# A change to a kernel

A Trainium2 kernel in raw Bass. Each change is traced through the code before it is run; then its result is given, and at the end why.

## The inputs

From the reference program:

~~~python
D_MODEL = 2048
BATCH = 1
SEQ = 256
DEPTH = 1
HEAD_DIM = 64
D_MIX = D_MODEL
N_MIX_HEADS = D_MIX // HEAD_DIM
N_CONV_GROUPS = N_MIX_HEADS // 4
N_FOX_HEADS = (N_MIX_HEADS - N_CONV_GROUPS) // 2
N_NSA_HEADS = N_MIX_HEADS - N_CONV_GROUPS - N_FOX_HEADS
NSA_GROUP = 4
N_NSA_KV = N_NSA_HEADS // NSA_GROUP
D_FOX = N_FOX_HEADS * HEAD_DIM
D_NSA = N_NSA_HEADS * HEAD_DIM
D_NSA_KV = N_NSA_KV * HEAD_DIM
D_CONV = N_CONV_GROUPS * HEAD_DIM
IN_SPLITS = (D_FOX, D_FOX, D_FOX, N_FOX_HEADS,
             D_NSA, D_NSA_KV, D_NSA_KV, D_NSA_KV, D_NSA_KV, D_NSA_KV, D_NSA_KV, 3 * N_NSA_HEADS,
             D_CONV, D_CONV)
D_IN = sum(IN_SPLITS)
D_FF = 4 * D_MODEL
Q_BLOCK = 128
CMP_LEN = 32
CMP_STRIDE = 16
SEL_LEN = 64
N_SEL = 16
WINDOW = 512
CONV_WIDTH = 31
N_BUCKETS = 32
MAX_DISTANCE = 128
EPS = 1e-6
NEG = -1e30
BIG = 1e9
kernel_name = "hybrid_fox_nsa_conformer_adaln_trunk"
_drawn_inputs = setup_inputs
def setup_inputs(seed: int = 0) -> dict:
    key = jax.random.key(seed)
    ks = jax.random.split(key, 24)
    n = jax.random.normal
    f32 = jnp.float32
    L, Dh = CMP_LEN, HEAD_DIM
    return {
        "x": n(ks[0], (BATCH, SEQ, D_MODEL), f32),
        "c": n(ks[1], (BATCH, D_MODEL), f32),
        "w_mod": n(ks[2], (DEPTH, D_MODEL, 6 * D_MODEL), f32) * (0.5 * D_MODEL ** -0.5),
        "b_mod": n(ks[3], (DEPTH, 6 * D_MODEL), f32) * 0.02,
        "norm1_g": 1.0 + 0.05 * n(ks[4], (DEPTH, D_MODEL), f32),
        "w_in": n(ks[5], (DEPTH, D_MODEL, D_IN), f32) * D_MODEL ** -0.5,
        "b_f": jax.random.uniform(ks[6], (DEPTH, N_FOX_HEADS), f32, 3.0, 6.0),
        "w_cmp_k": n(ks[7], (DEPTH, L, Dh, Dh), f32) * (L * Dh) ** -0.5,
        "w_cmp_v": n(ks[8], (DEPTH, L, Dh, Dh), f32) * (L * Dh) ** -0.5,
        "pos_cmp": n(ks[9], (DEPTH, L, Dh), f32) * 0.5,
        "conv_w": n(ks[10], (DEPTH, CONV_WIDTH, D_CONV), f32) * CONV_WIDTH ** -0.5,
        "conv_b": n(ks[11], (DEPTH, D_CONV), f32) * 0.02,
        "conv_ln_g": 1.0 + 0.05 * n(ks[12], (DEPTH, D_CONV), f32),
        "conv_ln_b": n(ks[13], (DEPTH, D_CONV), f32) * 0.02,
        "w_out": n(ks[14], (DEPTH, D_MIX, D_MODEL), f32) * D_MIX ** -0.5,
        "norm2_g": 1.0 + 0.05 * n(ks[15], (DEPTH, D_MODEL), f32),
        "w_mlp1": n(ks[16], (DEPTH, D_MODEL, D_FF), f32) * D_MODEL ** -0.5,
        "w_mlp2": n(ks[17], (DEPTH, D_FF, D_MODEL), f32) * D_FF ** -0.5,
        "rel_bias": n(ks[18], (N_BUCKETS, N_NSA_HEADS), f32) * 0.5,
        "final_g": 1.0 + 0.05 * n(ks[19], (D_MODEL,), f32),
    }
def setup_inputs(seed=0):
    import zlib
    import numpy as np
    out = dict(_drawn_inputs(seed))
    spreads = {}
    factors = {'norm1_g': 6.885,
     'b_f': 4.004,
     'conv_b': 29.718,
     'conv_ln_g': 24.863,
     'conv_ln_b': 62.929,
     'rel_bias': 2.702,
     'norm2_g': 4.973,
     'pos_cmp': 3.029}
    for name, (base, spread) in spreads.items():
        noise = np.random.default_rng([zlib.crc32(name.encode()), seed]).standard_normal(out[name].shape)
        drawn = base * np.exp(spread * noise) if base else spread * noise
        out[name] = __import__('jax').numpy.asarray(drawn.astype(out[name].dtype))
    for name, factor in factors.items():
        out[name] = (out[name] * factor).astype(out[name].dtype)
    return out
~~~

## The kernel

This version passes the check below. Parts that the changes do not touch are left out, as marked.

~~~python
import math
from contextlib import ExitStack
import numpy as np
import concourse.bass as bass
from concourse import mybir
P = 128
D = 2048
S = 256
TT = S // P
KT = D // P
FF = 4 * D
HD = 64
NFOX = 12
NNSA = 12
NKV = 3
NCMP = 15
NCMP0 = 7
CMP_STRIDE = 16
CMP_LEN = 32
CONV_W = 31
CT = 4
D_CONV = CT * P
GW = 512
TAIL = 176
NB = 32
NEG = -1e30
EPS = 1e-6
QUARTERS = 4
HALVES = 8
N_IN = 11
G_OUT = N_IN
G_MLP = G_OUT + 4
N_GROUPS = G_MLP + 8 * QUARTERS
VCOLS = 2 * GW + TAIL
COL_F = 1152
COL_G = COL_F + NFOX
BPAD = 384
CONV_STEPS = CONV_W
assert CONV_W == 4 * (22 - 14) - 1
SUMS = 4 + 8
UNITS = 2 * N_IN
UNIT_HALVES = 4
HALF_K = KT // 2
SECTIONS = ["sh1", "sc1", "sh2", "g1", "sc2", "g2"]
SECTION_ACC = [0, 1, 0, 1, 0, 0]
MOD_FIRST = KT
MOD_AT = list(range(KT)) + list(range(20, 28))
MOD_IN = len(MOD_AT)
MOD_HEADS = [a for a in range(36) if a not in (9, 10, 11, 12, 13, 16)]
MOD_OUT = [4, 3, 3, 0]
assert MOD_FIRST + MOD_IN + len(MOD_HEADS) + sum(MOD_OUT) == 5 * KT
def view(ap, dims, shift=0):
    return bass.AP(ap.tensor, ap.offset + shift, [list(ap.ap[0])] + [list(d) for d in dims])
def build(nc, x_d, c_d, wmod_d, bmod_d, n1_d, n2_d, fg_d, main_d, tail_d, bf_d, wck_d, wcv_d, pos_d,
          convw_d, convb_d, lng_d, lnb_d, rel_d, onehot_d, out_d):
    f32, f32r = mybir.dt.float32, mybir.dt.float32r
    ALU, ACT, AX = mybir.AluOpType, mybir.ActivationFunctionType, mybir.AxisListType
    bias_scratch = nc.dram_tensor("bias_scratch", (NNSA, BPAD), f32, kind="Internal").ap()
    ctx = ExitStack()
    with ctx:
        def sb(name, shape, dt=f32, where=ctx):
            return where.enter_context(nc.sbuf_tensor(name, shape, dt))
        def sem(name):
            return ctx.enter_context(nc.semaphore(name))
        raw = [sb(f"raw{i}", [P, 4 * GW]) for i in range(4)]
        w_hi = [sb(f"w_hi{i}", [P, 2 * GW], f32r) for i in range(4)]
        w_lo = [sb(f"w_lo{i}", [P, 2 * GW], f32r) for i in range(4)]
        mod_raw = [sb(f"mod_raw{i}", [P, D]) for i in range(2)]
        acc = [sb(f"acc{i}", [P, D]) for i in range(2)]
        ident = sb("ident", [P, P])
        ones = sb("ones", [P, P])
        ones_conv = sb("ones_conv", [P, P])
        tri = sb("tri", [P, P])
        causal = sb("causal", [P, S])
        neg_id = sb("neg_id", [P, NFOX])
        neg_id_r = sb("neg_id_r", [P, NFOX], f32r)
        seen = sb("seen", [P, 1])
        c_col = sb("c_col", [P, KT])
        c_tmp = sb("c_tmp", [P, KT])
        c_act = sb("c_act", [P, KT])
        n1 = sb("n1", [P, KT])
        n2 = sb("n2", [P, KT])
        scale_h = sb("scale_h", [P, KT])
        shift_h = sb("shift_h", [P, KT])
        shift2 = sb("shift2", [P, KT])
        ssq = sb("ssq", [P, 3, TT, 4])
        mean_sq = sb("mean_sq", [P, TT])
        root = sb("root", [P, TT])
        rstd = sb("rstd", [P, TT])
        newton = sb("newton", [P, TT])
        bf_b = sb("bf_b", [P, NFOX])
        convw = sb("convw", [P, CT, CONV_W])
        convb = sb("convb", [P, CT])
        table = sb("table", [P, 3])
        lng = sb("lng", [P, CT])
        lnb = sb("lnb", [P, CT])
        pos_t = sb("pos_t", [P, CMP_LEN])
        rel_t = sb("rel_t", [NB, NNSA])
# ... lines 99 to 115 left out
        bias_p = sb("bias_p", [NNSA, BPAD], f32, phase)
        gap = sb("gap", [P, 24 * S + TT * VCOLS + CT * (CONV_W - 1 + S) + CT * S - (3 * D + S + BPAD)], f32, phase)
        xn_t = sb("xn_t", [P, KT, S], f32, phase)
        h_f = [sb(f"h_f{i}", [P, 2 * S], f32, phase) for i in range(2)]
# ... lines 120 to 122 left out
        val = sb("val", [P, TT, VCOLS], f32, phase)
        conv_in = sb("conv_in", [P, CT, CONV_W - 1 + S], f32, phase)
        conv_y = sb("conv_y", [P, CT, S], f32, phase)
        k_swap = sb("k_swap", [P, 3, S], f32, phase)
        score = [sb(f"score{i}", [P, 3 * P], f32, phase) for i in range(3)]
# ... lines 128 to 155 left out
        y_out = [raw[i] for i in range(4)]
        conv_p = [mix[:, i, 0:CT * S].rearrange("p (k t) -> p k t", k=CT) for i in range(TT)]
        p_cmp_t = z_t[:, 18:21, :]
        p_cmp = z_t[:, 0:3, :].rearrange("p k t -> p (k t)").rearrange("p (t h n) -> p t h n", t=TT, h=NNSA)
        s_cmp = z_t[:, 3:5, :].rearrange("p k t -> p (k t)")[:, 0:TT * NNSA * 16]\
            .rearrange("p (t h n) -> p t h n", t=TT, h=NNSA)
        var_b, root_b, inv_b, newton_b = (conv_in[:, i, 0:S] for i in range(4))
        pair = [ctx.enter_context(nc.psum_tensor(f"pair{i}", [P, 2 * GW], f32)) for i in range(2)]
        aux = [ctx.enter_context(nc.psum_tensor(f"aux{i}", [P, GW], f32)) for i in range(4)]
# ... lines 165 to 204 left out
        gate_row = sem("gate_row")
        conv_tap = sem("conv_tap")
        conv_sem = sem("conv_sem")
        ln_ps = sem("ln_ps")
        ln_root = sem("ln_root")
# ... lines 210 to 245 left out
        N_SMALL = 12
        def block_half(tensor, j, width):
            return tensor[(j // 2) % 4][:, (j % 2) * 2 * width:(j % 2 + 1) * 2 * width]
        def result_of(g, bank):
            by_feature = bank[:, :].rearrange("p (k t) -> p k t", k=4)
            if g == 0:
                return conv_in[:, :, CONV_W - 1:], by_feature
            if g == 1:
                return conv_y[:, :, :], by_feature
            if g < 8:
                return z_t[:, 4 * (g - 2):4 * (g - 1), :], by_feature
            at, width = {8: (2 * GW, TAIL), 9: (0, GW), 10: (GW, GW)}[g]
            return val[:, :, at:at + width], bank[:, :].rearrange("p (t n) -> p t n", t=TT)[:, :, 0:width]
        def final_part(i):
            return i // 2, slice(i % 2 * (D // 2), (i % 2 + 1) * (D // 2))
        QUERIES = (2, 3, 4)
        H_AT = [(9, 2), (9, 3), (10, 0), (10, 1)]
        block = ctx.enter_context(nc.Block())
        @block.sync
        def _(sp):
            def weights(g, q, source=None, tail=False):
                if isinstance(g, int) and g == 0:
                    sp.wait_ge(mod_step, MOD_FIRST - 4 + q + 2)
                else:
                    sp.wait_ge(lo_done, (g - 1) * 8 + 2 * q + 2)
                if source is None:
                    source = main_d[g * 4 + q, :, :]
                sp.dma_start(raw[q][:, 0:4 * (TAIL if tail else GW)], source).then_inc(raw_full[q], 16)
            def modulation(m, slot):
                if not (isinstance(m, int) and m < MOD_FIRST + 2):
                    sp.wait_ge(mod_step, m)
                sp.dma_start(mod_raw[slot][:, :], wmod_d[m, :, :]).then_inc(mod_full[slot], 16)
            for m in range(4):
                sp.dma_start(raw[m][:, :], wmod_d[m, :, :]).then_inc(raw_full[m], 16)
            def first_modulation(i):
                for r in range(4):
                    sp.wait_ge(mod_step, i * 4 + (r - 2))
                    sp.dma_start(raw[r][:, :], wmod_d[i * 4 + r, :, :]).then_inc(raw_full[r], 16)
            for tt in range(TT):
                sp.dma_start(x_a[:, tt, :], x_d[tt * P:(tt + 1) * P, :]).then_inc(x_in, 16)
            with sp.Fori(1, MOD_FIRST // 4) as i:
                first_modulation(i)
            m = MOD_FIRST
            for n in range(4 * N_IN):
                half, g = divmod(n // 2, N_IN)
                q = 2 * half + n % 2
                weights(n // 4, n % 4, tail_d[q, :, :] if g == 8 else main_d[g * 4 + q, :, :], g == 8)
                if n in MOD_AT:
                    modulation(m, m % 2)
                    m += 1
            for n in range(len(MOD_HEADS) + MOD_OUT[0]):
                modulation(m, m % 2)
                m += 1
                if n in (8, 12, 16, 20):
                    weights(G_OUT, n // 4 - 2)
            sp.wait_ge(mix_ready, 8)
            for tt in range(TT):
                sp.dma_start(x2[:, tt, :], x_d[tt * P:(tt + 1) * P, :]).then_inc(x2_in, 16)
            for i in range(1, 4):
                for q in range(4):
                    weights(G_OUT + i, q)
                    if q < MOD_OUT[i]:
                        modulation(m, m % 2)
                        m += 1
            def mlp_loads(q):
                for i in range(8):
                    for r in range(4):
                        weights(q * 8 + (G_MLP + i), r)
                        if i < 4 and r == 1:
                            modulation(q * 4 + (5 * KT + i), i % 2)
            mlp_loads(0)
            sp.wait_ge(evac_dve, 4)
            sp.dma_start(acc[1][:, :], fg_d.to_broadcast([P, D])).then_inc(fg_in, 16)
            with sp.Fori(1, QUARTERS) as q:
                mlp_loads(q)
            for i in range(4):
                tt, half = i // 2, i % 2
                sp.wait_ge(y_ok_act if i % 2 else y_ok, i // 2 + 1)
                sp.dma_start(out_d[tt * P:(tt + 1) * P, half * D // 2:(half + 1) * D // 2],
                             y_out[i][:, 0:D // 2]).then_inc(y_out_s, 16)
            sp.wait_ge(y_out_s, 4 * 16)
        @block.gpsimd
        def _(pool):
            n = 0
            def step(ins):
                nonlocal n
                ins.then_inc(pool_c, 1)
                n += 1
                pool.wait_ge(pool_c, n)
            step(nc.gpsimd.memset(ident[:, :], 0.0))
# ... lines 336 to 360 left out
        def _(act):
            A = nc.scalar.activation
            loads = [(c_col[:, :], c_d), (n1[:, :], n1_d), (n2[:, :], n2_d),
                     (rel_t[:, :], rel_d), (onehot[:, :], onehot_d),
                     (bf_b[:, :], bf_d.to_broadcast([P, NFOX])), (convw[:, :, :], convw_d),
                     (convb[:, :], convb_d), (lng[:, :], lng_d), (lnb[:, :], lnb_d),
                     (pos_t[0:HD, :], pos_d), (pos_t[HD:P, :], pos_d)]
            for dst, src in loads:
                act.dma_start(dst, src).then_inc(small_in, 16)
            assert len(loads) == N_SMALL
            act.wait_ge(small_in, 16 * N_SMALL)
            A(c_tmp[:, :], c_col[:, :], ACT.Sigmoid).then_inc(c_sig, 1)
            def sqrt_table(n):
                act.wait_ge(c_sig, 1)
                A(table[:, n:n + 1], c_tmp[:, 0:1], ACT.Sqrt)
# ... lines 376 to 385 left out
            for tt in range(TT):
                A(x_a[:, tt, :], x_a[:, tt, :], ACT.Copy, scale=rstd[:, tt:tt + 1]).then_inc(xn_ok, 1)
            act.wait_ge(bias_ps, 1)
            act.wait_ge(consts, 1)
            A(bias_p[:, P - 1:P - 1 + S], aux[3][0:NNSA, 0:S], ACT.Copy).then_inc(bias_row, 1)
            act.wait_ge(bias_row, 1)
            act.dma_start(bias_scratch[:, :], bias_p[:, :]).then_inc(bias_out, 16)
            for b in range(KT // 2):
                act.wait_ge(xt_ps, b + 1)
                A(xn_t[:, 2 * b:2 * b + 2, :], aux[b % 2][:, :].rearrange("p (k t) -> p k t", k=2),
                  ACT.Copy).then_inc(xt_ok, 1)
            def weight_hi(g, j, width=GW, first=False):
                act.wait_ge(raw_full[j // 2], (g + (1 + MOD_FIRST // 4)) * 16)
                if not (first and j < 4):
                    act.wait_ge(pe_half, g * 8 + j - 3)
                A(w_hi[j % 4][:, 0:2 * width], block_half(raw, j, width), ACT.Copy).then_inc(hi_done, 1)
            def scale_shift(b):
                if b >= 2:
                    act.wait_ge(h_ready, b - 1)
                for k in (2 * b, 2 * b + 1):
                    A(h_f[b % 2][:, (k % 2) * S:(k % 2 + 1) * S], xn_t[:, k, :], ACT.Identity,
                      bias=shift_h[:, k:k + 1], scale=scale_h[:, k:k + 1]).then_inc(h_ok, 1)
            for j in range(2):
                weight_hi(0, j, first=True)
            act.wait_ge(col_ok, 2)
            for b in range(HALF_K // 2):
                scale_shift(b)
                if b < 2:
                    weight_hi(0, 2 + b, first=True)
            def evacuate(g):
                act.wait_ge(pe_half, UNIT_HALVES * (g + 1))
                dst, src = result_of(g, pair[g % 2])
                A(dst, src, ACT.Copy, scale=HD ** -0.5 if g in QUERIES else 1.0).then_inc(evac_act, 1)
            act.wait_ge(bias_out, 16)
            for u in range(UNITS):
                for j in range(UNIT_HALVES):
                    if j == 2 and 1 <= u <= N_IN:
                        evacuate(u - 1)
                    if u == 13 and j == 3:
                        act.wait_ge(evac_add, 2)
                        A(conv_y[:, :, :], conv_y[:, :, :], ACT.Sigmoid).then_inc(conv_sig, 1)
                    tap = UNIT_HALVES * (u - 14) + j - 1
                    if tap >= 0:
                        act.wait_ge(conv_sem, max(1, tap - 1))
                        for ct in range(CT):
                            dst = conv_y[:, ct, :] if tap == 0 else conv_p[tap % 2][:, ct, :]
                            last = A(dst, conv_in[:, ct, tap:tap + S], ACT.Copy if tap else ACT.Identity,
                                     scale=convw[:, ct, tap:tap + 1], bias=0.0 if tap else convb[:, ct:ct + 1])
                        last.then_inc(conv_tap, 1)
                    if (u, j) in H_AT:
                        if (u, j) == H_AT[0]:
                            act.wait_ge(col_ok, 4)
                        scale_shift(HALF_K // 2 + H_AT.index((u, j)))
                    if u:
                        weight_hi(u // 2, u % 2 * UNIT_HALVES + j, TAIL if u % N_IN == 8 else GW)
                    if u == 21 and j == 0:
                        act.wait_ge(evac_add, 9)
                        A(gate[:, :, :], val[:, :, COL_G:COL_G + 3 * NNSA], ACT.Sigmoid)\
                            .then_inc(gate_ok, 1)
                        act.wait_ge(lf_in, 1)
                        A(lf[1][:, :, :], lf[1][:, :, :], ACT.Exp, scale=-1.0).then_inc(lf_exp, 1)
            act.wait_ge(pe_half, 8 * N_IN)
            act.wait_ge(bias_out, 16)
            diag = bass.AP(bias_scratch.tensor, bias_scratch.offset, [[1, P], [BPAD, NNSA], [1, S]])
            act.dma_start(bias_t[:, :, :], diag).then_inc(bias_in, 16)
            for h in range(2):
                act.dma_start(wck[h * HD:(h + 1) * HD, :, :], wck_d[h, :, :, :]).then_inc(cmp_w_in, 16)
                act.dma_start(wcv[h * HD:(h + 1) * HD, :, :], wcv_d[h, :, :, :]).then_inc(cmp_w_in, 16)
            def conv_norm(part):
                if part == 0:
                    act.wait_ge(ln_var, 1)
                    A(root_b, var_b, ACT.Sqrt).then_inc(ln_root, 1)
                else:
                    act.wait_ge(ln_y, 1)
                    A(conv_in[:, :, 0:S], conv_y[:, :, :], ACT.Sigmoid).then_inc(ln_sig, 1)
            def attend(a):
                if a < 36:
                    sign = 1.0 if a < NFOX else -1.0
                    act.wait_ge(s_biased, a + 1)
                    A(score[a % 3][:, 0:P], score[a % 3][:, 0:P], ACT.Exp, scale=sign,
                      bias=neg_max[:, 2 * a:2 * a + 1], accum_out=row_sum[:, 2 * a:2 * a + 1])
                    A(score[a % 3][:, P:3 * P], score[a % 3][:, P:3 * P], ACT.Exp, scale=sign,
                      bias=neg_max[:, 2 * a + 1:2 * a + 2], accum_out=row_sum[:, 2 * a + 1:2 * a + 2])\
                        .then_inc(p_ready, 1)
                b = a - 2
                if 0 <= b < 36:
                    act.wait_ge(t_ready, b + 1)
                    if b >= 2:
# ... lines 474 to 491 left out
            for b in range(8):
                if b < 6:
                    act.wait_ge(mt_ps, b + 1)
                    A(act_hi[:, 2 * b:2 * b + 2, :], aux[b % 2][:, :].rearrange("p (k t) -> p k t", k=2),
                      ACT.Copy).then_inc(mt_hi, 1)
                else:
                    if b == 6:
                        act.wait_ge(mt_ps, 6)
                    A(act_hi[:, 2 * b:2 * b + 2, :], conv_y[:, 2 * (b - 6):2 * (b - 6) + 2, :],
                      ACT.Copy).then_inc(mt_hi, 1)
            def squares(n, cg, sums, junk):
                act.wait_ge(x2_sum, sums)
                for tt in range(TT):
                    A(junk[tt][:, cg * GW:(cg + 1) * GW], x2[:, tt, cg * GW:(cg + 1) * GW], ACT.Square,
                      accum_out=ssq[:, n, tt, cg:cg + 1]).then_inc(act_sq, 1)
# ... lines 507 to 531 left out
            def mlp_quarter(q, first=False, final=False):
                for i in range(8):
                    g = q * 8 + (G_MLP + i)
                    for j in range(HALVES):
                        if j == 4 and 1 <= i <= 4:
                            act.wait_ge(pe_half, g * 8)
                            if not (first and i == 1):
                                act.wait_ge(u_ready, q * 4 + (i - 1))
                            A(relu[:, :], pair[i % 2][:, :], ACT.Relu).then_inc(evac_act, 1)
                        if j == 7 and final and i >= 5:
                            squares(2, i - 5, SUMS - 4 + (i - 4), mod_raw)
                        if j == 4 and final and i == 4:
                            act.wait_ge(pe_mod, 8)
                            for cg in range(4):
                                A(acc[0][:, cg * GW:(cg + 1) * GW], aux[cg][:, :], ACT.Copy)\
                                    .then_inc(gate_row, 1)
                        if not (first and i == 0 and j < 4):
                            weight_hi(g, j)
            mlp_quarter(0, first=True)
# ... lines 551 to 563 left out
        def _(pe):
            mm = nc.tensor.matmul
            def transposed_group(g, par, ready, reach, halves=HALVES, k0=0):
                for j in range(halves):
                    if ready is not None:
                        pe.wait_ge(ready, reach(j))
                    pe.wait_ge(lo_done, g * halves + (j + 1))
# ... lines 571 to 583 left out
            def straight_group(g, par, a_hi, a_lo, ready, reach, width=GW, halves=HALVES, k0=0):
                for j in range(halves):
                    if ready is not None:
                        pe.wait_ge(ready, reach(j))
                    pe.wait_ge(lo_done, g * halves + (j + 1))
# ... lines 589 to 600 left out
            def columns(a, bank, at, tiles=range(KT)):
                for k in tiles:
                    last = mm(bank[:, at + k:at + k + 1], acc[a][:, k * P:(k + 1) * P], ones[:, 0:1],
                              start=True, stop=True)
                last.then_inc(pe_mod, 1)
            def rows(a, banks):
                for cg in range(4):
                    last = mm(banks[cg], ones[:, :], acc[a][:, cg * GW:(cg + 1) * GW], start=True, stop=True)
                last.then_inc(pe_mod, 1)
# ... lines 610 to 627 left out
            def unit(u, par, half, group=straight_group, width=GW, ready=False):
                h_at = (h_ready, lambda j: half * UNIT_HALVES + j + 1) if ready else (None, None)
                extra = dict(halves=UNIT_HALVES, k0=half * HALF_K)
                if group is straight_group:
                    extra["width"] = width
                group(u, par, *([] if group is transposed_group else [act_hi, act_lo]), *h_at, **extra)
            unit(0, 0, 0, transposed_group, ready=True)
            unit(1, 1, 0, transposed_group)
# ... lines 636 to 639 left out
            for u in range(8, N_IN):
# ... lines 641 to 645 left out
                pe.wait_ge(evac_act, u - 1)
                unit(u, u % 2, 0, width=TAIL if u == 8 else GW)
            for u in (N_IN, N_IN + 1):
                pe.wait_ge(evac_act, u - 1)
# ... lines 650 to 669 left out
            def key_of(a, base):
                if a < NFOX:
                    return z_t[base:base + HD, 12 + a // 2, :]
                n = (a - NFOX) // NNSA * NKV + (a - NFOX) % NNSA // 4
                if n % 2 == a % 2:
                    return z_t[base:base + HD, 21 + n // 2, :]
                return k_swap[base:base + HD, n // 2, :]
# ... lines 677 to 695 left out
            def transposes(a):
                pe.wait_ge(p_ready, a + 1)
                if a == 0:
                    pe.wait_ge(evac_add, N_IN)
                if a >= 2:
                    pe.wait_ge(t_act, a - 1)
                for n in range(3):
                    last = nc.tensor.transpose(t_bank[a % 2][:, n * P:(n + 1) * P],
                                               score[a % 3][:, n * P:(n + 1) * P], ident[:, :])
                last.then_inc(t_ready, 1)
            def outputs(a):
                pe.wait_ge(t_act, a + 1)
                unit, r = a // 4, a % 4
                if r == 0 and unit >= 2:
                    pe.wait_ge(o_used, unit - 1)
                at = a * HD if a < NFOX else NFOX * HD + ((a - NFOX) // NNSA * NKV + (a - NFOX) % NNSA // 4) * HD
                out = [o_bank[unit % 2][:, (tt * 4 + r) * HD:(tt * 4 + r + 1) * HD] for tt in range(TT)]
                pt = prob_t[a % 2]
                mm(out[0], pt[:, 0:P], val[:, 0, at:at + HD], start=True, stop=True)
                mm(out[1], pt[:, P:2 * P], val[:, 0, at:at + HD], start=True, stop=False)
                mm(out[1], pt[:, 2 * P:3 * P], val[:, 1, at:at + HD], start=False, stop=True).then_inc(o_ready, 1)
            for a in range(36 + 3):
                if a == 2:
                    pe.wait_ge(conv_sem, CONV_STEPS)
                    for ct in range(CT):
                        last = mm(aux[3][:, 0:S], ones_conv[:, :], conv_y[:, ct, :], start=ct == 0,
                                  stop=ct == CT - 1)
                    last.then_inc(ln_ps, 1)
                if a == 5:
                    pe.wait_ge(ln_sq, 1)
                    for ct in range(CT):
                        last = mm(aux[3][:, S:2 * S], ones_conv[:, :], conv_in[:, ct, 0:S], start=ct == 0,
                                  stop=ct == CT - 1)
                    last.then_inc(ln_ps, 1)
                if a == 14:
# ... lines 731 to 804 left out
            for b in range(KT // 2):
                pe.wait_ge(xn_ok, TT + (TT if b < 4 else 2 * TT))
                if b >= 2:
                    pe.wait_ge(h_ok, 2 * (KT // 2 + b - 1))
# ... lines 809 to 814 left out
            def mlp_up(q):
                with pe.Fori(0, 2) as i:
                    for par in range(2):
                        pe.wait_ge(evac_dve, q * 4 + (3 + par))
                        pe.wait_ge(evac_act, q * 4 + i * 2 + (N_IN - 1 + par))
                        transposed_group(q * 8 + i * 2 + (G_MLP + par), (1 + par) % 2, h2_ready, lambda j: j + 1)
            def mlp_down(q, i, par):
                pe.wait_ge(evac_act, q * 4 + (N_IN + 3 + par))
                pe.wait_ge(evac_dve, q * 4 + i + 3)
                straight_group(q * 8 + i + (G_MLP + 4), (1 + par) % 2, u_hi, u_lo, u_ready,
                               lambda j: q * 4 + (j // 2 + 1))
# ... lines 826 to 836 left out
        def _(dve):
            v = nc.vector
            TS, TTn, STT = v.tensor_scalar, v.tensor_tensor, v.scalar_tensor_tensor
            chain = [0]
            def link(ins):
                ins.then_inc(dve_c, 1)
                chain[0] += 1
                dve.wait_ge(dve_c, chain[0])
            def weight_lo(g, j, width=GW):
                dve.wait_ge(hi_done, g * 8 + (j + 1))
                TTn(w_lo[j % 4][:, 0:2 * width], block_half(raw, j, width),
                    w_hi[j % 4][:, 0:2 * width].bitcast(f32), ALU.subtract).then_inc(lo_done, 1)
            def early_modulation(m, src, full, arrivals):
                half, section, n = m // KT, m // 8 % 2, m % 8
                dve.wait_ge(full, arrivals)
                if half == 0 and n == 0:
                    dve.wait_ge(acc_init[section], 16)
                out = acc[section][:, half * (D // 2):(half + 1) * (D // 2)]
                dve.wait_ge(mod_step, m + 1)
                STT(out, src[:, 0:D // 2], c_act[:, 2 * n:2 * n + 1], out, ALU.mult, ALU.add).then_inc(mod_mid, 1)
                dve.wait_ge(mod_mid, m + 1)
                STT(out, src[:, D // 2:D], c_act[:, 2 * n + 1:2 * n + 2], out, ALU.mult, ALU.add)\
                    .then_inc(mod_step, 1)
            def modulation(m, k, section, src, full, arrivals, first=False):
                dve.wait_ge(full, arrivals)
                if first:
                    dve.wait_ge(acc_init[section], 16)
                dve.wait_ge(mod_step, m + 1)
                out = acc[SECTION_ACC[section]][:, :]
                STT(out, src[:, :], c_act[:, bass.ds(k, 1)], out, ALU.mult, ALU.add).then_inc(mod_step, 1)
            def later_modulation(m):
                n = m - MOD_FIRST
                modulation(m, m % KT, m // KT, mod_raw[n % 2], mod_full[n % 2], 16 * (n // 2 + 1), m % KT == 0)
            def inverse_rms(n):
                dve.wait_ge(act_sq, 4 * TT * (n + 1))
                link(v.tensor_reduce(newton[:, :], ssq[:, n, :, :], AX.X, ALU.add))
                TS(mean_sq[:, :], newton[:, :], 1.0 / D, EPS, ALU.mult, ALU.add).then_inc(dve_ms, 1)
                dve.wait_ge(act_root, n + 1)
                link(v.reciprocal(rstd[:, :], root[:, :]))
                link(TTn(newton[:, :], rstd[:, :], rstd[:, :], ALU.mult))
                link(TTn(newton[:, :], newton[:, :], mean_sq[:, :], ALU.mult))
                link(TS(newton[:, :], newton[:, :], -0.5, 1.5, ALU.mult, ALU.add))
                TTn(rstd[:, :], rstd[:, :], newton[:, :], ALU.mult).then_inc(rstd_ok, 1)
            dve.wait_ge(c_sig, 1)
            TTn(c_act[:, :], c_tmp[:, :], c_col[:, :], ALU.mult).then_inc(mod_step, 1)
            for m in range(MOD_FIRST):
                if m == 10:
                    inverse_rms(0)
                early_modulation(m, raw[m % 4], raw_full[m % 4], 16 * (m // 4 + 1))
            first_tiles, last_tiles = slice(0, HALF_K), slice(HALF_K, KT)
            def scale_shift(tiles):
                shift, scale = (slice(at + tiles.start, at + tiles.stop) for at in (0, KT))
                v.tensor_copy(shift_h[:, tiles], aux[2][:, shift]).then_inc(col_ok, 1)
                STT(scale_h[:, tiles], aux[2][:, scale], 1.0, n1[:, tiles], ALU.add, ALU.mult).then_inc(col_ok, 1)
            for j in range(2):
                weight_lo(0, j)
            dve.wait_ge(pe_mod, 2)
            scale_shift(first_tiles)
            def split_h(n, source, ready, pairs=range(KT // 2)):
                for b in pairs:
                    dve.wait_ge(h_ok, KT * n + 2 * b + 2)
                    src = source[b % 2][:, :].rearrange("p (k t) -> p k t", k=2)
                    v.tensor_copy(act_hi[:, 2 * b:2 * b + 2, :], src).then_inc(h_hi, 1)
                    dve.wait_ge(h_hi, KT // 2 * n + b + 1)
                    TTn(act_lo[:, 2 * b:2 * b + 2, :], src, act_hi[:, 2 * b:2 * b + 2, :].bitcast(f32),
                        ALU.subtract).then_inc(ready, 1)
            def add_tap(tap):
                if tap < 0:
                    dve.wait_ge(conv_sig, 1)
                    TTn(conv_in[:, :, CONV_W - 1:], conv_in[:, :, CONV_W - 1:], conv_y[:, :, :], ALU.mult)\
                        .then_inc(conv_sem, 1)
                elif tap > 0:
                    dve.wait_ge(conv_tap, tap + 1)
                    dve.wait_ge(conv_sem, tap)
                    TTn(conv_y[:, :, :], conv_y[:, :, :], conv_p[tap % 2], ALU.add).then_inc(conv_sem, 1)
            def add_result(u):
                dve.wait_ge(pe_half, UNIT_HALVES * (u + 1))
                dve.wait_ge(evac_act, u - N_IN + 1)
                dst, src = result_of(u - N_IN, pair[u % 2])
                if u - N_IN in QUERIES:
                    STT(dst, src, HD ** -0.5, dst, ALU.mult, ALU.add).then_inc(evac_add, 1)
                else:
                    TTn(dst, dst, src, ALU.add).then_inc(evac_add, 1)
            for b in range(HALF_K // 2):
                split_h(0, h_f, h_ready, [b])
                if b < 2:
                    weight_lo(0, 2 + b)
            dve.wait_ge(bias_out, 16)
            link(v.memset(conv_in[:, :, 0:CONV_W - 1], 0.0))
            m = MOD_FIRST
            for u in range(UNITS):
                for j in range(UNIT_HALVES):
                    if j == 2 and u > N_IN:
                        add_result(u - 1)
                    if (u, j) == (14, 0):
                        add_tap(-1)
                    if u:
                        weight_lo(u // 2, u % 2 * UNIT_HALVES + j, TAIL if u % N_IN == 8 else GW)
                    if UNIT_HALVES * (u - 14) + j - 1 > 0:
                        add_tap(UNIT_HALVES * (u - 14) + j - 1)
                    if j % 2 and 2 * u + j // 2 in MOD_AT:
                        i = m - MOD_FIRST
                        if m < 2 * KT:
                            early_modulation(m, mod_raw[i % 2], mod_full[i % 2], 16 * (i // 2 + 1))
                        else:
                            later_modulation(m)
                        m += 1
                    if (u, j) == (9, 1):
                        dve.wait_ge(pe_mod, 4)
                        scale_shift(last_tiles)
                    if (u, j) in H_AT:
                        b = HALF_K // 2 + H_AT.index((u, j))
                        split_h(0, h_f, h_ready, [b])
                    if u == 20 and j == 3:
                        dve.wait_ge(evac_add, 9)
                        link(TTn(lf[0][:, :, :], val[:, :, COL_F:COL_F + NFOX],
                                 view(bf_b[:, :], [[0, TT], [1, NFOX]]), ALU.add))
                        STT(lf[1][:, :, :], lf[0][:, :, :], -1.0, lf[0][:, :, :], ALU.mult, ALU.max)\
                            .then_inc(lf_in, 1)
                    if u == 21 and j == 2:
                        e, r, r2, s = (lf[i][:, :, :] for i in (1, 2, 3, 4))
                        dve.wait_ge(lf_exp, 1)
                        link(TS(r, e, 2.0, None, ALU.add))
                        link(v.reciprocal(r, r))
                        link(TTn(r, r, e, ALU.mult))
                        link(TTn(r2, r, r, ALU.mult))
                        link(TS(s, r2, 1.0 / 15, None, ALU.mult))
                        for odd in (13, 11, 9, 7, 5, 3):
                            link(STT(s, s, 1.0 / odd, r2, ALU.add, ALU.mult))
                        link(STT(s, s, 1.0, r, ALU.add, ALU.mult))
                        link(TS(lf[0][:, :, :], lf[0][:, :, :], 0.0, None, ALU.min))
                        STT(log_f[:, :, :], s, -2.0, lf[0][:, :, :], ALU.mult, ALU.add).then_inc(lf_ok, 1)
                    if u == 21 and j == 3:
                        dve.wait_ge(gate_ok, 1)
# ... lines 971 to 981 left out
            def bias_of(h, tt):
                n = (tt + 1) * P
                return view(bias_t[:, h, :], [[-1, n]], n - 1)
            def cmp_bias(tt, count):
                at = S - 1 - (CMP_LEN - 1) if tt else P - 1 - (CMP_LEN - 1)
                return view(bias_t[:, :, :], [[S, NNSA], [-CMP_STRIDE, count]], at)
            def compress_inputs(n):
                dve.wait_ge(evac_add, 8)
                dst, tokens, blocks = ((0, 0, 16), (1, 16, 15))[n]
                for odd in range(2):
                    src = z_t[odd * HD:(odd + 1) * HD, 18:21, :]
                    pos = view(pos_t[odd * HD:(odd + 1) * HD, :], [[0, 3], [0, blocks], [1, 16]], 16 * dst)
                    out = view(cmp_in[dst * HD:(dst + 1) * HD, odd:odd + 1, :],
                               [[2 * S, 3], [16, blocks], [1, 16]])
                    last = TTn(out, view(src, [[S, 3], [16, blocks], [1, 16]], tokens), pos, ALU.add)
                last.then_inc(cmp_x, 1)
            def outputs(unit):
# ... lines 999 to 1001 left out
                if a >= NFOX:
# ... lines 1003 to 1007 left out
                    at = NFOX * HD + h * HD
                else:
                    at = a * HD
                r = view(row_r[:, :], [[1, TT], [2, 4], [0, HD]], 2 * a)
                out = view(mix[:, :, :], [[(NFOX + NNSA) * HD, TT], [HD, 4], [1, HD]], at)
                bank = view(o_bank[unit % 2], [[4 * HD, TT], [HD, 4], [1, HD]])
                if a < 24:
                    TTn(out, bank, r, ALU.mult).then_inc(o_used, 1)
                else:
                    t = view(add_t[:, :], [[4 * HD, TT], [HD, 4], [1, HD]])
                    TTn(t, bank, r, ALU.mult).then_inc(o_used, 1)
                    dve.wait_ge(o_used, unit + 1)
                    link(TTn(out, out, t, ALU.add))
            for a in range(36 + 5):
                if a < 36:
# ... lines 1023 to 1026 left out
                    if a < NFOX:
                        for tt, (at, n) in enumerate(((0, P), (P, S))):
                            biased = STT(sc[:, at:at + n], ps[:, at:at + n], f_q[:, tt, a:a + 1],
                                         causal[:, S - n:S], ALU.add, ALU.add)
                        link(biased)
                        for tt, (at, n) in enumerate(((0, P), (P, S))):
                            last = v.tensor_reduce(neg_max[:, 2 * a + tt:2 * a + tt + 1], sc[:, at:at + n],
                                                   AX.X, ALU.max, negate=True)
                    else:
                        if a == NFOX:
                            dve.wait_ge(bias_in, 16)
                        h = (a - NFOX) % NNSA
                        for tt, (at, n) in enumerate(((0, P), (P, S))):
                            last = v.tensor_tensor_reduce(
                                out=sc[:, at:at + n], in0=ps[:, at:at + n], in1=bias_of(h, tt), scale=-1.0,
                                scalar=3e38, op0=ALU.add, op1=ALU.min,
                                accum_out=neg_max[:, 2 * a + tt:2 * a + tt + 1])
                    last.then_inc(s_biased, 1)
# ... lines 1045 to 1047 left out
                if a >= 5 and (a - 5) % 4 == 3:
                    outputs((a - 5) // 4)
                if a in MOD_HEADS:
                    later_modulation(m)
                    m += 1
# ... lines 1053 to 1055 left out
                if a == 2:
                    dve.wait_ge(ln_ps, 1)
                    link(TTn(conv_y[:, :, :], conv_y[:, :, :], view(aux[3][:, 0:S], [[0, CT], [1, S]]),
                             ALU.subtract))
                    TTn(conv_in[:, :, 0:S], conv_y[:, :, :], conv_y[:, :, :], ALU.mult).then_inc(ln_sq, 1)
                if a in (12, 13):
                    dve.wait_ge(pe_half, 8 * N_IN)
                    compress_inputs(a - 12)
                if a == 6:
                    dve.wait_ge(ln_ps, 2)
                    TS(var_b, aux[3][:, S:2 * S], EPS, None, ALU.add).then_inc(ln_var, 1)
                if a == 9:
                    dve.wait_ge(ln_root, 1)
                    link(v.reciprocal(inv_b, root_b))
                    link(TTn(newton_b, inv_b, inv_b, ALU.mult))
                    link(TTn(newton_b, newton_b, var_b, ALU.mult))
                    link(TS(newton_b, newton_b, -0.5, 1.5, ALU.mult, ALU.add))
                    link(TTn(inv_b, inv_b, newton_b, ALU.mult))
                if a == 10:
                    link(TTn(conv_y[:, :, :], conv_y[:, :, :], view(conv_in[:, 2, 0:S], [[0, CT], [1, S]]),
                             ALU.mult))
                if a == 11:
                    for ct in range(CT):
                        last = TS(conv_y[:, ct, :], conv_y[:, ct, :], lng[:, ct:ct + 1], lnb[:, ct:ct + 1],
                                  ALU.mult, ALU.add)
                    last.then_inc(ln_y, 1)
                if a == 16:
                    dve.wait_ge(ln_sig, 1)
                    link(TTn(conv_y[:, :, :], conv_y[:, :, :], conv_in[:, :, 0:S], ALU.mult))
                if a == 15:
                    v.memset(v_cmp[:, :, :], 0.0)
# ... lines 1087 to 1105 left out
                if a == 23:
                    dve.wait_ge(cmp_ps, 3)
                    for tt, count in enumerate((NCMP0, NCMP)):
                        last = TTn(s_cmp[:, tt, :, 0:count],
                                   view(aux[3][:, :], [[16, NNSA], [1, count]], tt * NNSA * 16),
                                   cmp_bias(tt, count), ALU.add)
                    last.then_inc(cmp_sb, 1)
                    dve.wait_ge(cmp_sb, 4)
                    flat = s_cmp[:, :, :, :].rearrange("p t h n -> p (t h) n")
                    link(v.tensor_reduce(cmp_m[:, :], flat, AX.X, ALU.max))
                    TTn(flat, flat, view(cmp_m[:, :], [[1, TT * NNSA], [0, 16]]), ALU.subtract).then_inc(cmp_x, 1)
                if a == 27:
                    dve.wait_ge(cmp_exp, 1)
                    probs = view(p_cmp[:, :, :, :], [[32, TT * NNSA], [1, 16]])
                    link(v.tensor_reduce(cmp_m[:, :], probs, AX.X, ALU.add))
                    link(v.reciprocal(cmp_r[:, :], cmp_m[:, :]))
                    r3 = cmp_r[:, :].rearrange("p (t h) -> p t h", t=TT)
# ... lines 1123 to 1148 left out
            def gated(bank3, row, cols, done):
                gate3 = view(row[:, cols], [[0, TT], [1, GW]])
                if done:
                    dve.wait_ge(x2_sum, done)
                TTn(upd3, bank3, gate3, ALU.mult).then_inc(evac_dve, 1)
            upd3 = upd[:, :].rearrange("p (t n) -> p t n", t=TT)
            bank3 = [pair[i][:, :].rearrange("p (t n) -> p t n", t=TT) for i in range(2)]
            def out_residual(i):
                dve.wait_ge(pe_half, 8 * (G_OUT + i + 1))
                if i == 0:
                    dve.wait_ge(x2_in, 16 * TT)
                    dve.wait_ge(gate_row, 4)
                cols = slice(i * GW, (i + 1) * GW)
                gated(bank3[(1 + i) % 2], acc[1], cols, i)
                dve.wait_ge(evac_dve, i + 1)
                TTn(x2[:, :, cols], x2[:, :, cols], upd3, ALU.add).then_inc(x2_sum, 1)
            m = MOD_FIRST + MOD_IN + len(MOD_HEADS)
            for i in range(4):
# ... lines 1167 to 1178 left out
            dve.wait_ge(pe_mod, 7)
            STT(scale_h[:, :], aux[2][:, KT:2 * KT], 1.0, n2[:, :], ALU.add, ALU.mult).then_inc(col_ok, 1)
            inverse_rms(1)
            dve.wait_ge(rstd_ok, 2)
# ... lines 1183 to 1186 left out
            def square(q, i):
                tiles = slice(4 * i, 4 * i + 4)
                r3 = relu[:, :].rearrange("p (k t) -> p k t", k=4)
                dve.wait_ge(evac_act, q * 4 + (N_IN + i + 1))
                TTn(relu[:, :], relu[:, :], relu[:, :], ALU.mult).then_inc(u_step, 1)
                dve.wait_ge(u_step, q * 8 + (2 * i + 1))
                v.tensor_copy(u_hi[:, tiles, :], r3).then_inc(u_step, 1)
                dve.wait_ge(u_step, q * 8 + (2 * i + 2))
                TTn(u_lo[:, tiles, :], r3, u_hi[:, tiles, :].bitcast(f32), ALU.subtract).then_inc(u_ready, 1)
            def down_sum(q, cg, first=False):
                cols = slice(cg * GW, (cg + 1) * GW)
                dve.wait_ge(pe_half, q * 64 + 8 * (G_MLP + 4 + cg + 1))
                if first:
                    v.tensor_copy(y[:, :, cols], bank3[(1 + cg) % 2]).then_inc(evac_dve, 1)
                else:
                    dve.wait_ge(evac_dve, q * 4 + (cg + 1))
                    TTn(y[:, :, cols], y[:, :, cols], bank3[(1 + cg) % 2], ALU.add).then_inc(evac_dve, 1)
            def gate_y():
                dve.wait_ge(gate_row, 8)
                dve.wait_ge(evac_dve, 4 + 4 * (QUARTERS - 1))
                for cg in range(4):
                    cols = slice(cg * GW, (cg + 1) * GW)
                    link(TTn(y[:, :, cols], y[:, :, cols], view(acc[0][:, cols], [[0, TT], [1, GW]]), ALU.mult))
                    TTn(x2[:, :, cols], x2[:, :, cols], y[:, :, cols], ALU.add).then_inc(x2_sum, 1)
                    yield
            def down_last(cg):
                cols = slice(cg * GW, (cg + 1) * GW)
                done = 4 * QUARTERS + cg + 1
                dve.wait_ge(pe_half, 8 * (N_GROUPS - 4 + cg + 1))
                gated(bank3[(1 + cg) % 2], acc[0], cols, 8 + cg)
                dve.wait_ge(evac_dve, done)
                TTn(x2[:, :, cols], x2[:, :, cols], upd3, ALU.add).then_inc(x2_sum, 1)
                dve.wait_ge(x2_sum, 8 + cg + 1)
                TTn(y[:, :, cols], x2[:, :, cols], view(acc[1][:, cols], [[0, TT], [1, GW]]), ALU.mult)\
                    .then_inc(y_gain, 1)
# ... lines 1222 to 1254 left out
def t5_one_hot():
    n = np.arange(S)
    exact = NB // 2
    nf = np.maximum(n, 1).astype(np.float32)
    large = exact + (np.log(nf / np.float32(exact)) / np.float32(math.log(128 / exact))
                     * np.float32(NB - exact)).astype(np.int32)
    bucket = np.where(n < exact, n, np.minimum(large, NB - 1))
    return np.ascontiguousarray((np.arange(NB)[:, None] == bucket[None, :]).astype(np.float32))
def blocks(w):
    n = w.shape[1] // GW
    return w.reshape(4, 4, P, n, GW).transpose(3, 0, 2, 1, 4).reshape(n * 4, P, 4 * GW)
def by_partition(a, tiles):
    return np.ascontiguousarray(np.asarray(a).reshape(tiles, P).T)
def kernel(x, c, w_mod, b_mod, norm1_g, w_in, b_f, w_cmp_k, w_cmp_v, pos_cmp, conv_w, conv_b, conv_ln_g,
# ... lines 1269 to 1312 left out
    for name, a in host.items():
        a = np.ascontiguousarray(a)
        arrays[f"in_{name}"] = a
        args.append(nc.dram_tensor(f"in_{name}", a.shape, mybir.dt.from_np(a.dtype), kind="ExternalInput").ap())
    out = nc.dram_tensor("out", (S, D), mybir.dt.float32, kind="ExternalOutput").ap()
# ... lines 1318 to 1324 left out
~~~

## The check

Each version is built for the chip and then run in the instruction-level simulator with its race detector on. The run must end, and the outputs must be finite and agree with the reference within bounds. A version can fail by a data race, a semaphore race, a deadlock, NaN or inf, wrong values, a read of memory that it has not written, or a refusal by the build. The simulator fills memory that was never written with NaN and refuses most reads of bytes that still belong to an earlier tile.

## Change 1, to the kernel above

~~~diff
--- before.py
+++ after.py
@@ -36,6 +36,8 @@
 COL_G = COL_F + NFOX
 BPAD = 384
 CONV_STEPS = CONV_W
+VECTOR_TAPS = [tap for tap in range(1, CONV_W) if tap % 3 == 2]
+SCALAR_TAPS = [tap for tap in range(CONV_W) if tap not in VECTOR_TAPS]
 assert CONV_W == 4 * (22 - 14) - 1
 SUMS = 4 + 8
 UNITS = 2 * N_IN
@@ -46,8 +48,8 @@
 MOD_FIRST = KT
 MOD_AT = list(range(KT)) + list(range(20, 28))
 MOD_IN = len(MOD_AT)
-MOD_HEADS = [a for a in range(36) if a not in (9, 10, 11, 12, 13, 16)]
-MOD_OUT = [4, 3, 3, 0]
+MOD_HEADS = [a for a in range(36) if a not in (9, 10, 11, 12, 13, 16, 24, 28)]
+MOD_OUT = [4, 4, 4, 0]
 assert MOD_FIRST + MOD_IN + len(MOD_HEADS) + sum(MOD_OUT) == 5 * KT
 def view(ap, dims, shift=0):
     return bass.AP(ap.tensor, ap.offset + shift, [list(ap.ap[0])] + [list(d) for d in dims])
@@ -286,11 +288,14 @@
             with sp.Fori(1, MOD_FIRST // 4) as i:
                 first_modulation(i)
             m = MOD_FIRST
+            for n in range(2):
+                modulation(m, m % 2)
+                m += 1
             for n in range(4 * N_IN):
                 half, g = divmod(n // 2, N_IN)
                 q = 2 * half + n % 2
                 weights(n // 4, n % 4, tail_d[q, :, :] if g == 8 else main_d[g * 4 + q, :, :], g == 8)
-                if n in MOD_AT:
+                if n and n in MOD_AT and m < MOD_FIRST + MOD_IN:
                     modulation(m, m % 2)
                     m += 1
             for n in range(len(MOD_HEADS) + MOD_OUT[0]):
@@ -425,10 +430,11 @@
                         act.wait_ge(evac_add, 2)
                         A(conv_y[:, :, :], conv_y[:, :, :], ACT.Sigmoid).then_inc(conv_sig, 1)
                     tap = UNIT_HALVES * (u - 14) + j - 1
-                    if tap >= 0:
-                        act.wait_ge(conv_sem, max(1, tap - 1))
+                    if tap in SCALAR_TAPS:
+                        n = SCALAR_TAPS.index(tap)
+                        act.wait_ge(conv_sem, SCALAR_TAPS[n - 2] + 1 if n > 2 else 1)
                         for ct in range(CT):
-                            dst = conv_y[:, ct, :] if tap == 0 else conv_p[tap % 2][:, ct, :]
+                            dst = conv_y[:, ct, :] if tap == 0 else conv_p[n % 2][:, ct, :]
                             last = A(dst, conv_in[:, ct, tap:tap + S], ACT.Copy if tap else ACT.Identity,
                                      scale=convw[:, ct, tap:tap + 1], bias=0.0 if tap else convb[:, ct:ct + 1])
                         last.then_inc(conv_tap, 1)
@@ -905,10 +911,17 @@
                     dve.wait_ge(conv_sig, 1)
                     TTn(conv_in[:, :, CONV_W - 1:], conv_in[:, :, CONV_W - 1:], conv_y[:, :, :], ALU.mult)\
                         .then_inc(conv_sem, 1)
+                elif tap in VECTOR_TAPS:
+                    dve.wait_ge(conv_sem, tap)
+                    for ct in range(CT):
+                        last = STT(conv_y[:, ct, :], conv_in[:, ct, tap:tap + S], convw[:, ct, tap:tap + 1],
+                                   conv_y[:, ct, :], ALU.mult, ALU.add)
+                    last.then_inc(conv_sem, 1)
                 elif tap > 0:
-                    dve.wait_ge(conv_tap, tap + 1)
+                    n = SCALAR_TAPS.index(tap)
+                    dve.wait_ge(conv_tap, n + 1)
                     dve.wait_ge(conv_sem, tap)
-                    TTn(conv_y[:, :, :], conv_y[:, :, :], conv_p[tap % 2], ALU.add).then_inc(conv_sem, 1)
+                    TTn(conv_y[:, :, :], conv_y[:, :, :], conv_p[n % 2], ALU.add).then_inc(conv_sem, 1)
             def add_result(u):
                 dve.wait_ge(pe_half, UNIT_HALVES * (u + 1))
                 dve.wait_ge(evac_act, u - N_IN + 1)
~~~

### Trace

1. The hunks in order.
   - Constants: new `VECTOR_TAPS` and `SCALAR_TAPS`.
   - `MOD_HEADS` loses 24 and 28; `MOD_OUT` becomes `[4, 4, 4, 0]`.
   - Sync queue: loads m=16 and 17 into `mod_raw[0]`, `mod_raw[1]` move ahead of the weight loop, whose condition changes (semaphores `mod_full`, `mod_step`).
   - ScalarE: only scalar taps run; the wait on `conv_sem` and the `conv_p` index change.
   - VectorE `add_tap`: a new branch multiplies and adds into `conv_y` directly from `conv_in` and `convw`; the scalar branch is indexed by n.

2. Constants. The vector taps are 2, 5, ..., 29, ten of them. The scalar taps are 0, 1, 3, 4, 6, 7, ..., 27, 28, 30, twenty-one of them. For the modulation, `MOD_IN` is 16+8=24, the heads give 36-8=28 and the out groups 12. 16+24+28+12=80=5*16, so the assert holds.

3. Sync load count. Two early loads bring m to 18. In the loop, n=1..15 gives 15 loads (m=18..32), and n=20..26 gives seven (m=33..39). At n=27, m is 40 and `m < MOD_FIRST + MOD_IN` is false. The total is 24. VectorE still consumes m=16..39 at indices 0..15 and 20..27 with `mod_raw[i % 2]`, and (m-16)%2 equals m%2, so slots and the 16-per-arrival counts of `mod_full` match.

4. Do the two early loads overwrite something still in use in `mod_raw`? They skip their own wait. However, the queue has just left `first_modulation(3)`, whose last wait is `mod_step` >= 3*4+1 = 13. That value needs m=0..11 finished, hence `inverse_rms(0)`, which precedes m=10 and waits `act_sq` >= 8. Even the initial squares would be complete. No printed line uses `mod_raw` between that point and the old position. Any alias in lines 128 to 155 is unseen.

5. Slot reuse. m=18 waits `mod_step` >= 18. The count is one for `c_act` plus one per tile, so tiles 0..16 are finished and slot 0 is free; its previous arrival was already waited for. The middle load m=33 at n=20 waits for tile 31, consumed at (7, 3). The last, m=39 at n=26, waits for tile 37, at index 25. Two DMAs of one slot are never in flight together.

6. Can loading one tile further ahead block the weights in a cycle? Block n is consumed at unit n//2, and tile index n follows it there. At n=1 the queue issues block 1, then m=18 waits for tile 16 at (0, 1). VectorE reaches that after `weight_lo(0, 2)` and `weight_lo(0, 3)`, which need only block 1, already issued. ScalarE's `weight_hi(0, 2)` and `(0, 3)` need the same block, and group 0's first unit on PE needs `lo_done` 4. Blocks 2 and 3 are first wanted in u=1. For n up to 15, the load after block n waits for index n-1, which needs only block n-1. At n=21, m=34 waits for tile 32 at index 20, needing block 20. No cycle forms.

7. Heads and out groups. The sync queue issues 28+4=32 loads, m=40..71, then 72..75 and 76..79 beside groups 1 and 2. VectorE runs m=40..67 in the heads, and its printed start for the out groups is `MOD_FIRST + MOD_IN + len(MOD_HEADS)` = 68. The load of m=71 waits for tile 69, in out group 0; m=74 waits for tile 72, from group 1's first block. Each needs only blocks already issued. The `weights(G_OUT, ...)` calls at n=8, 12, 16, 20 remain within 32.

8. Section 3 (m=48..63) now ends at a=31 instead of 29. Does a reader wait at an earlier head for its end? The PE lines that wait on `mod_step` for the gate rows are left out, as are lines 1167 to 1178. The printed consumer, `out_residual(0)`, waits `gate_row` >= 4 after the heads. Section 2 still ends at a=7, because both new exclusions lie after it. Nothing printed breaks.

9. `conv_sem` by hand. `add_tap(-1)` makes it 1. Tap 1 waits `conv_tap` >= 2 and `conv_sem` >= 1, then makes it 2. Tap 2, vector, waits 2 and its last `STT` makes it 3. Tap 3, n=2, waits `conv_tap` >= 3 and `conv_sem` >= 3, making 4. In general tap t leaves t+1. Tap 15 is n=10: it waits `conv_tap` >= 11 and leaves 16. Tap 30, n=20, waits `conv_tap` >= 21 and leaves 31, which PE's `CONV_STEPS` wait requires.

10. `conv_p` reuse. n=1 writes slot 1 and n=2 writes slot 0; n=0 wrote `conv_y`, so neither has a predecessor in `conv_p`. n=3 (tap 4) waits for 1+1=2: tap 1 has been added from slot 1. n=4 (tap 6) waits 4: tap 3 has been added. n=20 (tap 30) has n-2=18, tap 27, waits 28. Each wait names exactly the previous reader of the slot. VectorE reads `conv_p[n % 2]` with the same n.

11. Is the vector branch ordered after its operands? `conv_y` from ScalarE's tap 0 is covered by tap 1's `conv_tap` >= 2. `conv_in` was multiplied in `add_tap(-1)`, covered by `conv_sem`; its zero columns were linked. `convw` arrives by a ScalarE-issued DMA: that engine waits `small_in` for all twelve loads before the instruction that raises `c_sig`, and VectorE waits `c_sig`. The four `STT`s touch separate `ct` rows. Only the last increments; the Trainium skill gives VectorE a strict FIFO, and the following tap waits for that increment, as the skill demands for a same-engine read after write.

12. Operand legality. The scalar is a `[P, 1]` fp32 column, both tensors start at partition 0 in SBUF, and input and output `conv_y` are identical ranges, 256 elements each. The tap slice ends at 30+256=286, the row's width.

13. Could ScalarE and VectorE stall each other? VectorE's tap t follows `weight_lo`, which needs the ScalarE `weight_hi` of the same (u, j), issued after ScalarE's own tap. ScalarE waits only for taps at least two earlier. The chain always moves back in time. A later overwrite of `conv_in` at a=2 follows `ln_ps`, hence `conv_sem` 31 and every tap read.

14. No fault follows from the printed lines. The riskiest new access is VectorE's `STT` on `conv_y` with ScalarE filling `conv_p` ahead; `dve.wait_ge(conv_sem, tap)` and the `SCALAR_TAPS[n - 2] + 1` wait close it. The remaining doubt is the left-out consumers of the gate section. The forecast is a pass.

Verdict before the run: it passes the check (chance of passing: 88 in 100).

### Result

The version passed the check.

## Why change 1 passed

A near version deadlocked:

~~~text
DeadlockException: Deadlock detected!
simulate(): machine quiescent with 23 timeline(s) still parked — deadlock:
  core 0 I-106: parked on SemWait { wait: SyncWait { sync_type: semaphore, id: 117, ant_name: Some("mod_step"), wait_mode: sem_ge_imm, wait_value: Some(18), wait_reg: None }, receive_overhead_ns: 0 }
  core 0 I-2665: parked on SemWait { wait: SyncWait { sync_type: semaphore, id: 136, ant_name: Some("h_ready"), wait_mode: sem_ge_imm, wait_value: Some(2), wait_reg: None }, receive_overhead_ns: 12 }
[cut]
~~~

From that version to this one:

~~~diff
--- before.py
+++ after.py
@@ -296,5 +296,5 @@
                 q = 2 * half + n % 2
                 weights(n // 4, n % 4, tail_d[q, :, :] if g == 8 else main_d[g * 4 + q, :, :], g == 8)
-                if n in MOD_AT and m < MOD_FIRST + MOD_IN:
+                if n and n in MOD_AT and m < MOD_FIRST + MOD_IN:
                     modulation(m, m % 2)
                     m += 1
~~~

The place most likely to break was the sync queue once loads m=16 and m=17 moved ahead of the weight blocks. The next load, m=18, is the first that waits: `sp.wait_ge(mod_step, m)` needs `mod_step` 18, one for `c_act` plus tiles 0 to 16. VectorE consumes tile 16 at (0, 1), after the `split_h` loop that also runs `weight_lo(0, 2)` and `weight_lo(0, 3)`. Those need `weight_hi` of block 1, in `raw[1]`.

In `if n and n in MOD_AT and m < MOD_FIRST + MOD_IN:` the word `n` holds m=18 back until block 1 has been issued, so tile 16 can finish.

The near version lacks it. At n=0 the queue parks on m=18 before issuing block 1. `weight_hi(0, 2)` has no data and VectorE stops in `weight_lo(0, 2)` with `h_ready` at 1. The message shows `mod_step` with `wait_value: Some(18)`, and `h_ready` with `wait_value: Some(2)`, PE's wait in unit 0. The rest of the cycle is read from the code, since the message is cut. The rule comes from the code: a queue runs its waits in order, so a wait must not depend on something issued behind it.

On a chip. No chip run of this version is shown, and a pass in the simulator leaves that open.

The trace in hindsight. The forecast was right. Step 6 decided it: m=18 after block 1, tile 16 behind `weight_lo(0, 2)` and `weight_lo(0, 3)`, which need block 1. Loading m=18 one block earlier makes the cycle of which the near version's message shows the wait on `mod_step`.

One small slip, step 13: "ScalarE waits only for taps at least two earlier". Tap 0 waits `conv_sem` 1, raised by `add_tap(-1)`, one place earlier. It still closes, since that runs at (14, 0) and tap 0 at (14, 1). Another, step 6: "which needs only block n-1" is false at n=1, where index 0 needs block 1, as the same step says just before; that exception is why the load cannot follow block 0.

Step 4 left aliases of `mod_raw` open, and step 8 the unseen readers of section 3, now ending at a=31. Step 7's place for tile 72 also rested on left-out lines. The pass settles these for the simulated run only.

To carry over. When a change issues loads further ahead on an in-order queue, take the first load that waits and trace back the consumer that its wait names: everything that this consumer needs from that queue must already have been issued on it.
